# A change to a kernel

A Trainium2 kernel in raw Bass. Each change is traced through the code before it is run; then its result is given, and at the end why.

## The inputs

From the reference program:

~~~python
D_MODEL = 1024
BATCH = 1
SEQ = 256
DEPTH = 2
CTX_LEN = 256
GRID_W = 64
MLA_HEADS = 8
QK_NOPE_DIM = 64
QK_ROPE_DIM = 32
QK_HEAD_DIM = QK_NOPE_DIM + QK_ROPE_DIM
V_HEAD_DIM = 64
Q_LORA_RANK = 256
KV_LORA_RANK = 128
MLA_OUT = MLA_HEADS * V_HEAD_DIM
CONV_DIM = 512
CONV_K = 3
IN_SPLITS = [Q_LORA_RANK,
             Q_LORA_RANK + KV_LORA_RANK,
             Q_LORA_RANK + KV_LORA_RANK + QK_ROPE_DIM,
             Q_LORA_RANK + KV_LORA_RANK + QK_ROPE_DIM + CONV_DIM,
             Q_LORA_RANK + KV_LORA_RANK + QK_ROPE_DIM + 2 * CONV_DIM]
D_IN = Q_LORA_RANK + KV_LORA_RANK + QK_ROPE_DIM + 3 * CONV_DIM
KV_COL_START = Q_LORA_RANK
KV_COL_END = Q_LORA_RANK + KV_LORA_RANK + QK_ROPE_DIM
MIX_WIDTH = MLA_OUT + CONV_DIM
D_FF = 2816
N_MOD = 9
ROPE_BASE = 10000.0
EPS = 1e-6
Q_BLOCK = 128
ATTN_SCALE = 1.0 / math.sqrt(QK_HEAD_DIM)
HEAD_DIM = 64
ROPE_THETA = 10000.0
NEG_INF = -1e30
NA_HEADS = 8
NA_WIN_H = 8
NA_WIN_W = 16
DIFF_HEADS = 4
SWA_BLOCK = 128
def setup_inputs(seed=0):
    out = dict(first_inputs(seed))
    for name, value in second_inputs(seed + 1).items():
        if name != "x":
            out[name + "_2"] = value
    return out
def setup_inputs(seed=0):
    import zlib
    import numpy as np
    out = dict(_drawn_inputs(seed))
    spreads = {}
    factors = {'ctx': 3.274,
     'b_ada': 2.979,
     'q_norm_w': 8.0,
     'kv_norm_w': 8.0,
     'norm1_g_2': 5.319,
     'norm2_g_2': 4.097,
     'na_rpb_2': 8.0,
     'diff_lambda_2': 4.436,
     'diff_subln_g_2': 4.998,
     'swa_sink_2': 8.0}
    for name, (base, spread) in spreads.items():
        noise = np.random.default_rng([zlib.crc32(name.encode()), seed]).standard_normal(out[name].shape)
        drawn = base * np.exp(spread * noise) if base else spread * noise
        out[name] = __import__('jax').numpy.asarray(drawn.astype(out[name].dtype))
    for name, factor in factors.items():
        out[name] = (out[name] * factor).astype(out[name].dtype)
    return out
~~~

## The kernel

This version passes the check below. Parts that the changes do not touch are left out, as marked.

~~~python
from contextlib import ExitStack
from functools import lru_cache
import concourse.bass as bass
import numpy as np
from concourse import mybir
F32 = mybir.dt.float32
F32R = mybir.dt.float32r
U32 = mybir.dt.uint32
BF16 = mybir.dt.bfloat16
ALU = mybir.AluOpType
ACT = mybir.ActivationFunctionType
AX = mybir.AxisListType.X
P = 128
D = 1024
KC = D // P
TL, TC = 256, 256
# ... lines 17 to 28 left out
TILES = 4
# ... lines 30 to 38 left out
HD = 64
# ... lines 40 to 42 left out
PH, NKEYS, TOPK = 8, 128, 16
# ... lines 44 to 49 left out
SLOTS = 8
UNIT = 2048
# ... lines 52 to 54 left out
BLOCK = 16
GROUP = 8
# ... lines 57 to 78 left out
    out += [("odd_in", 5, UNIT), ("odd_v", 1, UNIT), ("odd_out", 4, UNIT)] + peer(1)
    return out
ORDER = {0: (3, 2, 0, 1), 1: (0, 1)}
PICKED = 3
DENSE = {0: 3 * P, 1: TL}
# ... lines 84 to 89 stand in the diff
    tile, between, blocks = (16, 2, DENSE[0] // BLOCK) if l == 0 else (28, 4, DENSE[1] // BLOCK)
    first = tile * len(ORDER[l])
    tiles = [range(j * tile, j * tile + tile) for j in range(len(ORDER[l]))]
    gates = [range(first + b * between, first + b * between + between) for b in range(blocks)]
    return tiles, gates, range(first + blocks * between, NKEYS)
# ... lines 95 to 97 left out
def routing_panels(l):
    tiles, gates, rest = routing_units(l)
    keys, picks, up, p = [0], {}, {}, 4
    for j, units in enumerate(tiles):
        for i, n in enumerate(units):
            if i == keys_at(l, j) and j + 1 < len(tiles):
# ... lines 104 to 115 left out
def picked_places():
    tiles, gates, rest = routing_units(0)
# ... lines 118 to 121 left out
def picked_unit(place):
    kind, k, c = place
    tiles, gates, rest = routing_units(0)
# ... lines 125 to 128 left out
def rest_picks():
    return [kind for kind, _, _ in picked_places()].index("rest")
# ... lines 131 to 134 left out
def row_buffer(q):
    if q < rest_picks():
        b = q % (ROW_BUFFERS + 1)
        return b if b < ROW_BUFFERS else 2 * ROW_BUFFERS
    if q < SLOT_PICKS:
        k = q - rest_picks()
# ... lines 141 to 145 left out
    before = [k for k in range(q) if row_buffer(k) == row_buffer(q)]
    return (before[-1] if before else None), len(before)
@lru_cache(maxsize=None)
def gathered_behind(q):
    before = row_before(q)[0]
    if q >= SLOT_PICKS:
        return 0 if before is None else 1 if before < SLOT_PICKS else picked_step(before) + 1
    if before is None:
        return 18 if row_buffer(q) <= 2 * ROW_BUFFERS else gathered_behind(rest_picks() + 2 * ROW_BUFFERS - 1)
    return min(picked_unit(picked_places()[before]) + 2, NKEYS - 1)
# ... lines 156 to 162 stand in the diff
    return len(split_beside(0)) if l == 1 else 0
def half_of(units, q):
    k = len(units) // 2
    return units[q * k:q * k + k]
def pool_splits(l, gates, n):
    before = 0 if l == 0 else NKEYS - len(split_beside(0))
    return before + n + 1 - sum(u <= n for u in split_beside(l))
def beside_units(name, slot):
    n_in, n_out = BESIDE[name]
    if slot >= FC:
        n, k, of = n_out, slot - FC + 1, BESIDE_OUT
    else:
        n, k, of = n_in, slot, BESIDE_IN
    return n * k // of - n * (k - 1) // of if 1 <= k <= of else 0
class Plan:
    def __init__(self):
        self.panel0, self.unit0, self.key_unit, self.up_unit, self.loads = {}, {}, {}, {}, []
        self.in_unit, self.out_unit, self.mod_unit, self.mod_read = {}, {}, {}, {}
        self.panels = self.units = 0
# ... lines 182 to 203 left out
        for l, name in ((0, "even"), (1, "odd")):
# ... lines 205 to 214 left out
            tiles = routing_units(l)[0]
            for j in range(len(tiles)):
                self.key_unit[l, j] = self.use(name, f"peer_keys_{l}", 0, UNIT, 16 + keys[j] + 3)
                first = 0 if j == 0 else tiles[j - 1][keys_at(l, j - 1)] // 2
# ... lines 219 to 261 left out
    for first, last, width in PAIR_BLOCKS:
# ... lines 263 to 271 left out
def build(nc, d, out_dram, stop=None):
    plan = Plan()
    lay, n_params = param_layout()
    with ExitStack() as ctx:
        sb = lambda name, shape: ctx.enter_context(nc.sbuf_tensor(name, shape, F32))
        sem = lambda name: ctx.enter_context(nc.semaphore(name))
# ... lines 278 to 282 left out
        ring, ring_at = placed("weight_ring", [P, SLOTS, UNIT])
# ... lines 284 to 286 left out
        ring_low = high_low("weight_ring_low", [P, SLOTS, UNIT], ring_at)
# ... lines 288 to 301 left out
        gates_dram = nc.dram_tensor("gates", [T // BLOCK, P, NKEYS * BLOCK], F32, kind="Internal").ap()
# ... lines 303 to 342 left out
        picked_done, picked_gelu, picked_turned = sem("picked_done"), sem("picked_gelu"), sem("picked_turned")
        rows_summed, first_rows, second_rows = sem("rows_summed"), sem("first_rows"), sem("second_rows")
        sums_turned = sem("sums_turned")
        squares_ready, root_ready, scaled_ready = sem("squares_ready"), sem("root_ready"), sem("scaled_ready")
        x_added, summed, inverse_ready, table_ready = sem("x_added"), sem("summed"), sem("inverse_ready"), sem("table_ready")
        normed = sem("normed")
        h_rounded, h_split = sem("h_rounded"), sem("h_split")
        up_rounded, up_split, up_split_dve = sem("up_rounded"), sem("up_split"), sem("up_split_dve")
# ... lines 351 to 367 left out
        keys_scored, keys_read, picks_ready = sem("keys_scored"), sem("keys_read"), sem("picks_ready")
# ... lines 369 to 371 left out
        gates_stored = [sem(f"gates_stored{b}") for b in range(2)]
        gates_loaded = [sem(f"gates_loaded{b}") for b in range(2)]
# ... lines 374 to 496 left out
        def parts_order(name):
            pairs, before = parts_of(name)
# ... lines 499 to 522 left out
        up_high = high_low("up_high", [P, 3, D], params_at, lay["bias"][0])
# ... lines 524 to 560 left out
        def gates_in(l, g):
            return gate_first[g % 2] if l == 0 else gate_rest[:, g % 2, 0:DENSE[1] // BLOCK]
# ... lines 563 to 593 left out
        def weight_unit(name, s, k):
            if name[:3] == "ffn":
                return plan.in_unit[name][k]
            first = dict(mix="in_{}", even="even_in", odd="odd_in", peer="peer_q_{}")[name.split("_")[0]]
# ... lines 598 to 659 left out
        def turns_before(name, i):
            jobs, dsts, subs = job_lists[name]
            pairs = range(len(subs), len(jobs) // 2)
# ... lines 663 to 726 left out
        def _(sp):
            first = lay["ident"][0]
            sp.dma_start(params[:, first:], d["params"][:, first:]).then_inc(params_loaded, 16)
            sp.dma_start(x[:, :, LAT], d["x"]).then_inc(x_loaded, 16)
            sp.dma_start(x[:, :, CTX], d["ctx"]).then_inc(x_loaded, 16)
            names = [name for _, name, _ in stages]
            last_panel = [last for *_, last in plan.loads]
            def load(u):
                _, stream, index, w, _ = plan.loads[u]
                if u - SLOTS in plan.mod_read:
                    sp.wait_ge(mod_units_read, plan.mod_read[u - SLOTS])
                elif u >= SLOTS:
                    sp.wait_ge(panel_done, last_panel[u - SLOTS])
                sp.dma_start(ring[:, u % SLOTS, 0:w], d[stream][index]).then_inc(slot_full[u % SLOTS], 16)
            def peer_loads(name, l, t):
                nt, b0, t0, p0 = t // P, at[name]["peer"], at[name]["ptile"], plan.panel0[name]
                t = DENSE[l]
                e0, blocks, stored0 = b0 * NKEYS, t // BLOCK, b0 * DENSE[0] // BLOCK
                gates, up = routing_units(l)[1], routing_panels(l)[2]
                gelu_out, gate_tile = gelu_parts[l], gate_tiles[l]
                def store_gelu(m):
                    sp.wait_ge(gelu_ready, e0 + 2 * m + 2)
                    sp.dma_start(gelu_dram[m, :, :, 0:t], gelu_out[:, m % 2, :, 0:t]).then_inc(gelu_stored[m % 2], 16)
                def store_gates(b):
                    sp.wait_ge(gates_copied, 4 * (stored0 + b + 1))
                    sp.dma_start(gates_dram[b], gate_tile[:, b % 2].rearrange("p f k -> p (f k)")).then_inc(gates_stored[b % 2], 16)
                def load_gelu(m):
# ... lines 754 to 761 stand in the diff
                    load(u)
                pair_of = {plan.up_unit[l, j]: j for j in range(PAIRS)}
                kept = 0
                down0 = plan.unit0[f"down_{l}"]
                for u in range(plan.up_unit[l, 0] + SLOTS, down0 + SLOTS):
                    if u == down0 and l == 1:
                        sp.wait_ge(picks_ready, t0 + nt)
                        load_gelu(0)
                        load_gelu(1)
                    load(u)
                    if u - SLOTS in pair_of:
                        j = pair_of[u - SLOTS]
                        store_gelu(j)
                        while kept < blocks and gates[kept][-1] < 2 * (j + (kept == blocks - 1)):
                            store_gates(kept)
# ... lines 777 to 797 stand in the diff
                    if m + SLOTS < PAIRS:
                        load(down0 + SLOTS + m)
                    sp.wait_ge(hidden_ready, e0 + 2 * (m + 1) + 2)
                    load_gelu(m + 5)
# ... lines 802 to 808 stand in the diff
                if u == plan.in_unit["ffn1_0"][2]:
                    sp.dma_start(params[:, 0:first], d["params"][:, 0:first]).then_inc(tables_loaded, 16)
                if u == plan.in_unit["ffn1_1"][2]:
                    sp.wait_ge(mod_units_read, sum(BESIDE["ffn1_0"] + BESIDE["ffn2_0"]))
                    sp.dma_start(cond_rows, d["cond_rows"]).then_inc(cond_rows_loaded, 16)
                if u == plan.unit0["even_in"]:
                    sp.wait_ge(mod_units_read, len(plan.mod_read))
                    sp.dma_start(param("bias"), d["bias"]).then_inc(bias_loaded, 16)
                if u == plan.in_unit["ffn2_1"][0] and "final1" in names:
                    sp.wait_ge(normed, at["mix_1"]["normed"])
                    sp.dma_start(x[:, :, CTX], d["ctx_2"]).then_inc(ctx2_loaded, 16)
# ... lines 820 to 826 left out
            if stop is None:
                sp.wait_ge(result_ready, 1)
            else:
                for e in passed:
                    sp.wait_ge(passed[e], len(stages))
            sp.dma_start(out_dram, h[:, :, LAT]).then_inc(out_stored, 16)
            sp.wait_ge(out_stored, 16)
# ... lines 834 to 839 left out
        def _(pe):
# ... lines 841 to 849 left out
            def first_products(name, s, blocks):
# ... lines 851 to 864 left out
                for bank, k, j0, cols in blocks:
                    pe.wait_ge(in_split, r0 + k + 1)
                    slot = weight_unit(name, s, k) % SLOTS
# ... lines 868 to 887 left out
            def mods_stage(name, s):
# ... lines 889 to 891 left out
                for kc in range(KC):
                    if kc == FIRST_SUMS:
                        pe.wait_ge(squares_ready, KC)
# ... lines 895 to 903 left out
            def keep_busy(bank, n):
                for _ in range(n):
                    mm(ps[bank][:, 0:TL], ident, param("cos1"), start=True, stop=True)
# ... lines 907 to 912 left out
            def sum_squares(bank, srcs, cols, q0):
                for k, src in enumerate(srcs):
                    pe.wait_ge(squares_ready, q0 + k + 1)
                    i = mm(ps[bank][:, 0:cols], ones[:], src, start=k == 0, stop=k == len(srcs) - 1)
                i.then_inc(panel_done, 1)
            def sums(name, s, k):
                q, t = at[name]["square"] + k, s.get("t", TL)
                pe.wait_ge(squares_ready, q + 1)
# ... lines 921 to 927 left out
            def joined_sums(name):
# ... lines 929 to 932 left out
                for last in (False, True):
                    if last:
                        keep_busy(s["scale_bank"], t // TL)
                        pe.wait_ge(squares_ready, q + KC)
                    else:
                        pe.wait_ge(squares_added, at[name]["joined"] + KC - 2)
                    for tt in range(t // P):
                        i = mm(ps[s["sum_bank"]][:, tt:tt + 1], squares_of(name, s, 0)[:, tt * P:tt * P + P], ones[:, 0:1],
                               start=not last and tt == 0, stop=last, skip_group_check=True)
                    i.then_inc(summed, 1)
                keep_busy(s["scale_bank"], 2)
            def pooled_sums(name):
# ... lines 945 to 950 stand in the diff
                        pe.wait_ge(squares_pooled, POOLED)
                    for tt in range(T // P):
                        i = mm(ps[s["sum_bank"]][:, tt:tt + 1], squares_of(name, s, k)[:, tt * P:tt * P + P], ones[:, 0:1],
                               start=k == KC - 2 and tt == 0, stop=k == KC - 1, skip_group_check=True)
                    i.then_inc(summed, 1)
            def norm_stage(name, s):
# ... lines 957 to 962 left out
                keep_busy(s["sum_bank"], 3 if s.get("t", TL) == TL else 5)
            def ffn_stage(name, s):
                t, f0, o0, r0 = s["t"], at[name]["ffn"] * FC, at[name]["ffn"] * KC, at[name]["rounds"]
                def gate_up(u, f):
                    pe.wait_ge(pair_free, f0 + f + 3)
                    pe.wait_ge(in_split, r0 + f + 1)
                    for m in range(2):
                        for kc in range(KC):
                            w = slice((m * KC + kc) * P, (m * KC + kc + 1) * P)
# ... lines 972 to 996 left out
            def out_product(name, t):
                b0, order, high = at[name]["parts"], parts_order(name), parts_high[name]
                late = len(parts_of(name)[0][max(parts_of(name)[0])])
                def product(dc, places):
                    slot = proj_unit(name, dc) % SLOTS
# ... lines 1002 to 1097 left out
            def h_projections(name, s, specs, p=0):
# ... lines 1099 to 1104 left out
                for k, j0, cols in specs:
                    pe.wait_ge(bank_free, f0 + p - 3)
                    pe.wait_ge(in_split, r0 + k + 1)
                    slot = weight_unit(name, s, k) % SLOTS
# ... lines 1109 to 1115 left out
            def value_rows(name, s, k0, width, p, tiles, half=None, bank0=None):
# ... lines 1117 to 1119 left out
                for tt in tiles:
                    pe.wait_ge(bank_free, f0 + p + tt - 3)
                for k in range(k0, k0 + KC // per):
                    pe.wait_ge(in_split, r0 + k + 1)
                    slot = weight_unit(name, s, k) % SLOTS
# ... lines 1125 to 1186 left out
            def peer_stage(name, s):
                l, t, f0 = s["l"], s["t"], at[name]["free"]
                t0, r0 = at[name]["ptile"], at[name]["rtile"]
# ... lines 1190 to 1192 left out
                blocks, e0, g0 = t // BLOCK, b0 * NKEYS, b0 * DENSE[0] // BLOCK
                tiles, gates, rest = routing_units(l)
                down_high = down_highs[l]
                def key_scores(j):
                    u, tt = plan.key_unit[l, j], ORDER[l][j]
                    full(u)
                    if j:
                        pe.wait_ge(keys_scored, 4 * (t0 + j))
# ... lines 1201 to 1230 left out
                def up(n):
                    slot = plan.up_unit[l, n // 2] % SLOTS
# ... lines 1233 to 1243 left out
                def down(n):
                    m, k = n // 2, n % 2
                    pe.wait_ge(hidden_ready, e0 + n + 1)
                    pe.wait_ge(down_split if k else down_split_dve, e0 // 2 + m + 1)
# ... lines 1248 to 1253 left out
                    for dc in (2, 3, 4, 5, 7, 6, 0, 1):
                        if n == 0 and dc in UP_BANKS:
                            pe.wait_ge(gelu_ready, e0 + NKEYS - {1: 0, 0: 1, 6: 2}[dc])
# ... lines 1257 to 1262 left out
                def rows_product(n, half):
                    m, k, slot, high, low = down_parts(n)
# ... lines 1265 to 1269 left out
                def chunk_product(n, dc):
                    m, k, slot, high, low = down_parts(n)
# ... lines 1272 to 1281 left out
                def last_pair():
                    pe.wait_ge(hidden_ready, e0 + NKEYS)
                    pe.wait_ge(down_split_dve, e0 // 2 + PAIRS)
                    pe.wait_ge(down_split, e0 // 2 + PAIRS)
# ... lines 1286 to 1299 left out
                    pe.wait_ge(picked_done, 2 * SLOT_PICKS)
# ... lines 1301 to 1324 left out
                pe.wait_ge(gates_copied, 4 * (g0 + blocks))
# ... lines 1326 to 1337 left out
        def _(act):
            A = nc.scalar.activation
            def round_unit(name, s, k):
# ... lines 1341 to 1346 left out
                A(unit_high(name, k), ring[:, u % SLOTS, :], ACT.Copy).then_inc(in_rounded, 1)
            def square(name, s, k):
# ... lines 1349 to 1362 left out
                A(squares_of(name, s, k)[:, 0:t], x[:, kc, 0:t], ACT.Square).then_inc(squares_ready, 1)
# ... lines 1364 to 1369 left out
            def norm_stage(name, s):
                t, tiles = s.get("t", TL), slice(0, s.get("t", TL) // P)
# ... lines 1372 to 1374 left out
                if s["before"] != "mods":
                    act.wait_ge(summed, at[name]["summed"] + s["sums"])
                    A(square_sum[:, tiles], ps[s["sum_bank"]][:, tiles], ACT.Sqrt, bias=eps[:, 0:1], scale=1.0 / D).then_inc(root_ready, 1)
# ... lines 1378 to 1392 left out
            def ffn_stage(name, s):
                t, f0, p0 = s["t"], at[name]["ffn"] * FC, plan.panel0[name]
                o0, q0 = at[name]["ffn"] * KC, p0 + 2 * FC
                def round_out(v):
# ... lines 1397 to 1403 left out
                    A(out_part(v), ring[:, u % SLOTS, 0:FH * P], ACT.Copy).then_inc(out_rounded, 1)
# ... lines 1405 to 1449 left out
            def round_proj(name, dc):
# ... lines 1451 to 1454 left out
                A(proj_weights(name, dc), ring[:, u % SLOTS, dc % 2 * D:dc % 2 * D + D], ACT.Copy).then_inc(proj_rounded, 1)
# ... lines 1456 to 1464 left out
            def attention(name):
# ... lines 1466 to 1493 left out
                def square_sub(i):
                    act.wait_ge(rows_ready, i + 1)
                    q = step_at(i)[1]
                    wait_for(act, sub_squared, 2 * (i // 4) + q)
                    A(sub_square, sub_rows[:, i // 4, q, :], ACT.Square, accum_out=sub_root[:, i // 4, q:q + 1])\
                        .then_inc(sub_squared, 1)
                pairs, before = parts_of(name)
                first = 4 * min(pairs) + 3
                exp(0)
                exp(1)
                for i in range(n + 5):
                    if i < n:
                        copy_turned(i)
                    if i + 2 < n:
                        exp(i + 2)
# ... lines 1509 to 1513 left out
                    if before and first <= i < first + len(before):
                        act.wait_ge(conv_ready, at[name]["conv"] + 1)
                        round_part(name, before[i - first])
                    if n - 5 <= i < n - 3:
                        round_proj(name, i - n + 5)
                    for p in range(ns, n // 4):
                        if i == back_slot(p):
                            copy_inverses(p)
                        if i == back_slot(p) + 3:
                            for kc in pairs.get(p - ns, ()):
# ... lines 1524 to 1529 left out
            def mix_stage(name, s):
# ... lines 1531 to 1533 left out
                for c, (src, cols, p) in enumerate(((mla_cq[:, 0], t, 0), (mla_cq[:, 1], t, 1), (mla_ckv, T, 2))):
                    act.wait_ge(bank_free, f0 + p + 1)
                    A(mla_sq[:, c, 0:cols], src[:, 0:cols], ACT.Square).then_inc(squares_ready, 1)
# ... lines 1537 to 1553 left out
                for tt in range(4):
                    act.wait_ge(panel_done, plan.panel0[name] + 28 + tt + 1)
                    A(mla_v[:, tt, :], ps[(28 + tt) % BANKS][:, :], ACT.Copy).then_inc(values_copied, 1)
# ... lines 1557 to 1563 left out
            def peer_stage(name, s):
                l, t, t0, p0 = s["l"], s["t"], at[name]["ptile"], plan.panel0[name]
                t, b0 = DENSE[l], at[name]["peer"]
                blocks, e0, g0 = t // BLOCK, b0 * NKEYS, b0 * DENSE[0] // BLOCK
                keys, picked, up, behind = routing_panels(l)
                tiles, gates, rest = routing_units(l)
                gelu_out, gate_tile, down_high = gelu_parts[l], gate_tiles[l], down_highs[l]
                def round_up(n):
                    u = plan.up_unit[l, n // 2]
                    act.wait_ge(slot_full[u % SLOTS], 16 * (u // SLOTS + 1))
                    if n >= 3:
                        act.wait_ge(panel_done, p0 + 16 + up[n - 3] + 1)
                    A(up_high[:, n % 3, :], ring[:, u % SLOTS, n % 2 * D:n % 2 * D + D], ACT.Copy).then_inc(up_rounded, 1)
                def gelu(n):
                    act.wait_ge(panel_done, p0 + 16 + up[n] + 1)
                    wait_for(act, gelu_stored[n // 2 % 2], 16 * (b0 * PAIRS // 2 + n // 4))
# ... lines 1580 to 1587 stand in the diff
                    b = q // 2
                    if q % 2 == 0:
                        wait_for(act, gates_stored[b % 2], 16 * (g0 // 2 + b // 2))
                    for c in range(2 * (q % 2), 2 * (q % 2) + 2):
                        act.wait_ge(gates_done, 4 * (g0 + b) + c + 1)
                        A(gate_tile[:, b % 2, :, 4 * c:4 * c + 4], ps[KEY_BANK + c][:, :].rearrange("p (t k) -> p k t", k=P),
# ... lines 1594 to 1609 left out
                copy_keys(0)
                for j, units in enumerate(tiles):
                    tt = ORDER[l][j]
                    for i, n in enumerate(units):
                        gelu(n)
                        if l == 0 and j == 0 and i == 2:
                            copy_rows()
# ... lines 1617 to 1625 stand in the diff
                    A(routed[:, :, tt * P:tt * P + P], ps[TURN_BANK][:, 0:3 * P].rearrange("p (a b) -> p a b", b=P),
                      ACT.Copy).then_inc(routed_copied, 1)
                for b in range(blocks):
                    for q in range(2 * b, 2 * b + 2):
                        if l == 0 and q == 0:
                            weigh_marks(0)
                        for n in half_of(gates[b], q % 2):
                            gelu(n)
                        if l == 0 and q + 1 < 2 * blocks:
                            weigh_marks(q + 1)
                        copy_gates(q)
                for n in rest[:-2]:
                    gelu(n)
                if l == 0:
                    for b in range(2):
                        act.wait_ge(gates_stored[b], 16 * blocks // 2)
                ud, q0 = plan.unit0[f"down_{l}"], p0 + 16 + behind
                def round_pair(m):
# ... lines 1644 to 1647 left out
                    for k in (1, 0):
                        A(down_high[:, m % 2, k, :], ring[:, u % SLOTS, k * D:k * D + D], ACT.Copy).then_inc(down_rounded, 1)
                def round_hidden(m, k):
                    act.wait_ge(hidden_made, e0 + 2 * m + k + 1)
# ... lines 1652 to 1659 left out
                for m in range(1, PAIRS):
# ... lines 1661 to 1664 left out
                    if l == 0 and m == 1:
                        act.wait_ge(picked_done, SLOT_PICKS)
# ... lines 1667 to 1693 left out
        def _(dve):
# ... lines 1695 to 1698 left out
            def take_rounds(name, rounds, first=0):
                for k, r in enumerate(rounds, first):
# ... lines 1701 to 1703 left out
                    tiles = lambda ap: ap.rearrange("p (j c) b -> p j c b", j=TILES)
                    V.tensor_tensor(tiles(mods[:, chunks, :]),
                                    ps[5 + m % 2][:, :].rearrange("p (c j r) -> p j c r", j=TILES, r=32)[:, :, :, 0:2],
                                    tiles(spread(bias_all[:, chunks], 2, 2)), ALU.add).then_inc(mods_ready, 1)
            def mods_stage(name, s):
# ... lines 1709 to 1712 left out
                V.tensor_tensor(h[:, 0, :], h[:, 0, :], h[:, 1, :], ALU.add).then_inc(squares_ready, KC)
# ... lines 1714 to 1739 left out
            def add_biases(units, first, last):
                dve.wait_ge(mod_units_read, units)
# ... lines 1742 to 1753 left out
            def second_gains():
# ... lines 1755 to 1760 left out
                part = h[:, KC - 1, 0:2 * HD]
# ... lines 1762 to 1764 left out
                V.tensor_reduce(lam_tmp[:, 0:2], part.rearrange("p (a b) -> p a b", a=2), AX, ALU.add).then_inc(lam_sums, 1)
# ... lines 1766 to 1773 left out
            def round_second(name, s):
                u = weight_unit(name, s, 1)
                dve.wait_ge(slot_full[u % SLOTS], 16 * (u // SLOTS + 1))
                V.tensor_copy(unit_high(name, 1), ring[:, u % SLOTS, :]).then_inc(second_rounded, 1)
# ... lines 1778 to 1789 left out
            def norm_stage(name, s):
                t, tiles = s.get("t", TL), s.get("t", TL) // P
                r = ps[s["scale_bank"]][:, 0:t]
                first = s["before"] == "mods"
                if "next" in s:
                    round_second(*s["next"])
                if not first:
                    dve.wait_ge(root_ready, at[name]["root"] + 1)
                    V.reciprocal(norm_scale[:, 0:tiles], square_sum[:, 0:tiles]).then_inc(inverse_ready, 1)
# ... lines 1799 to 1826 left out
            def join_squares(name, k):
                if name in norm_of and 1 <= k < KC - 1:
                    name, s = norm_of[name]
                    t, total = s.get("t", TL), squares_of(name, s, 0)
                    dve.wait_ge(squares_ready, at[name]["square"] + k + 1)
                    wait_for(dve, squares_added, at[name]["joined"] + k - 1)
                    V.tensor_tensor(total[:, 0:t], total[:, 0:t], squares_of(name, s, k)[:, 0:t], ALU.add).then_inc(squares_added, 1)
            def ffn_stage(name, s):
                t, f0, p0 = s["t"], at[name]["ffn"] * FC, plan.panel0[name]
                o0 = at[name]["ffn"] * KC
                def split_out(v):
                    slot = plan.out_unit[name][v] % SLOTS
# ... lines 1839 to 1890 left out
            def split_proj(name, dc):
                slot, w = proj_unit(name, dc) % SLOTS, slice(dc % 2 * D, dc % 2 * D + D)
# ... lines 1893 to 1902 left out
            def attention(name, beside_first_scores=lambda: None):
# ... lines 1904 to 1945 left out
                    V.tensor_tensor(dsts[p - ns], ps[6 + p % 2][:, LAT], rows_of(name)[:, p % 2].rearrange("p a b -> p (a b)"), ALU.mult)\
                        .then_inc(pairs_scaled, 1)
                def scale_sub(q):
                    for t in range(2):
                        o = V.tensor_scalar(sub_rows[:, q, t, :], sub_rows[:, q, t, :], sub_root[:, q, t:t + 1], None, ALU.mult)
                    o.then_inc(sub_scaled, 1)
                pairs, before = parts_of(name)
                first = 4 * min(pairs) + 3
                for i in range(3):
                    maximum(i)
                beside_first_scores()
                for i in range(n + 5):
                    if i % 2 and 4 * ns <= i < n:
                        inverses(i)
                    if i + 3 < n:
# ... lines 1961 to 1970 left out
                    if before and first + 2 <= i < first + 2 + len(before):
                        split_part(name, before[i - first - 2])
                    if n - 3 <= i < n - 1:
                        split_proj(name, i - n + 3)
                    for p in range(ns, n // 4 - 1):
                        if i == back_slot(p) + 4:
                            for kc in pairs.get(p - ns, ()):
# ... lines 1978 to 2103 left out
            def peer_stage(name, s):
                l, t, t0, p0 = s["l"], s["t"], at[name]["ptile"], plan.panel0[name]
# ... lines 2106 to 2113 left out
                b0, e0, r0 = at[name]["peer"], at[name]["peer"] * NKEYS, at[name]["rtile"]
                blocks, g0 = DENSE[l] // BLOCK, b0 * DENSE[0] // BLOCK
                gates, behind = routing_units(l)[1], routing_panels(l)[3]
                picked_at = {place: q for q, place in enumerate(picked_places())} if l == 0 else {}
                def picked_product(q):
                    dve.wait_ge(rows_gathered[row_buffer(q)], 16 * (row_before(q)[1] + 1))
                    row = picked_row(q).rearrange("p (a b) -> p a b", a=KC)
                    V.scalar_tensor_tensor(row, row, 1.0, picked_h, ALU.mult, ALU.mult, accum_out=picked_acts[:, q:q + 1])\
                        .then_inc(picked_done, 1)
                def picked_added(q):
# ... lines 2124 to 2126 left out
                    if k == 0:
                        dve.wait_ge(picked_gelu, 1)
                        link(V.tensor_tensor(picked_acts, picked_acts, pick_gates, ALU.mult))
                        V.tensor_scalar(picked_sum, row, picked_acts[:, 0:1], None, ALU.mult).then_inc(picked_done, 1)
                    else:
                        dve.wait_ge(picked_done, q)
                        V.scalar_tensor_tensor(picked_sum, row, picked_acts[:, k:k + 1], picked_sum, ALU.mult, ALU.add)\
                            .then_inc(picked_done, 1)
                def make_rows():
                    dve.wait_ge(rows_half, 2)
                    for k in range(2):
                        part = picked_h[:, 4 * k:4 * k + 4, :]
                        i = V.tensor_tensor(part, part, ps[KEY_BANK + 2 + k][:, :].rearrange("p (a b) -> p a b", a=4), ALU.add)
# ... lines 2140 to 2145 stand in the diff
                        if ("tile", j, passed_by[0]) in picked_at:
                            picked_product(picked_at["tile", j, passed_by[0]])
                        passed_by[0] += 1
                    for _ in range(2):
                        beside_routing()
                    dve.wait_ge(keys_scored, 4 * (t0 + j + 1))
# ... lines 2152 to 2179 left out
                    for first, last, width in PAIR_BLOCKS:
                        sums = cand[:, :, at16:at16 + (last - first) * width].rearrange("p h (a b) -> p h a b", b=width)
                        i = V.tensor_tensor(sums, spread(v[:, :, 0, first:last], 3, width), spread(v[:, :, 1, 0:width], 2, last - first), ALU.add)
                        if first == 0:
                            i.then_inc(keys_read, 1)
                        at16 += (last - first) * width
                    link(i)
                    top16(each(f16, PH), each(fi16, PH), each(cand, PH), each(cand2, PH))
                    V.tensor_tensor(soft, f16, f16[:, :, 0:1].to_broadcast([P, PH, TOPK]), ALU.subtract).then_inc(softmax_in, 1)
# ... lines 2189 to 2191 left out
                    link(V.tensor_scalar(mask_u, mask_u.bitcast(F32), -1.0, None, ALU.add))
                    link(V.tensor_tensor(second_u, fi16, mask_u, ALU.bitwise_and))
                    steps.count(V.tensor_copy(places[:, 1], second_u))
                    link(V.tensor_tensor(places[:, 0], fi16, second_u, ALU.subtract))
                    idx = i16f.rearrange("p (h m) k -> p h m k", m=2)
# ... lines 2197 to 2203 stand in the diff
                    beside_routing()
                    dve.wait_ge(softmax_out, t0 + j + 1)
                    link(V.tensor_reduce(soft_sum, soft, AX, ALU.add))
                    link(V.reciprocal(soft_inv, soft_sum))
# ... lines 2208 to 2215 left out
                def marks(q):
                    wait_for(dve, gates_done, 4 * g0 + 2 * (q - 1))
                    tokens = slice(q * SUB, q * SUB + SUB)
                    every = spread(turn_iota, 1, SUB)
                    V.tensor_tensor(second_mark[:, q % 2], every, spread(routed[:, 1, tokens], 2, P), ALU.is_equal)
                    first = first_mark[:, q % 2]
                    V.tensor_tensor(first, every, spread(routed[:, 0, tokens], 2, P), ALU.is_equal).then_inc(marks_ready, 1)
                    if l == 0:
# ... lines 2224 to 2240 stand in the diff
                ud, q0 = plan.unit0[f"down_{l}"], p0 + 16 + behind
                def weigh(m):
                    for k in range(2):
                        n = 2 * m + k
                        g = n // GROUP
                        if n % GROUP == 0:
                            dve.wait_ge(gates_loaded[g % 2], 32 * (b0 * (NKEYS // GROUP // 2) + g // 2 + 1))
# ... lines 2248 to 2250 left out
                        V.tensor_tensor(hidden, hidden, gates_in(l, g)[:, :, n % GROUP, :], ALU.mult).then_inc(hidden_made, 1)
                def split_hidden(m, k):
                    dve.wait_ge(hidden_rounded, e0 + 2 * m + k + 1)
                    high, low = hidden_parts(l, m, k)
                    subtract(low, gelu_in(l, m, k), high).then_inc(hidden_ready, 1)
                def split_down(m):
                    slot = (ud + m) % SLOTS
                    dve.wait_ge(down_rounded, e0 + 2 * m + 2)
                    subtract(ring_low[:, slot, 0:D], ring[:, slot, 0:D], down_highs[l][:, m % 2, 0, :]).then_inc(down_split_dve, 1)
                ends = [q for place, q in picked_at.items() if place[0] == "rest"]
# ... lines 2261 to 2312 left out
        def _(pool):
            G = nc.gpsimd
            steps = Steps(pool, pool_step)
            def mix_stage(name, s):
# ... lines 2317 to 2326 left out
                for k, src, dst in ((0, dict(b=-1), dict(a=1)), (2, dict(a=1), dict(b=-1))):
                    for c, n in segments:
                        part = conv_part[:, 0:TL - 1]
# ... lines 2330 to 2336 left out
            def peer_stage(name, s):
                l, b0 = s["l"], at[name]["peer"]
                e0 = b0 * NKEYS
                def gather(q):
                    before, n = row_before(q)
                    pool.wait_ge(index_ready, 1)
                    if before is not None:
                        pool.wait_ge(picked_done, before + 1)
                    elif row_buffer(q) > 2 * ROW_BUFFERS:
                        for b in range(2):
                            pool.wait_ge(gates_stored[b], 16 * (DENSE[0] // BLOCK) // 2)
# ... lines 2348 to 2351 left out
                for n in range(NKEYS):
                    if n not in beside:
                        slot = plan.up_unit[l, n // 2] % SLOTS
                        w = slice(n % 2 * D, n % 2 * D + D)
                        pool.wait_ge(up_rounded, e0 + n + 1)
# ... lines 2357 to 2362 left out
                for m in range(PAIRS):
                    slot = (ud + m) % SLOTS
                    pool.wait_ge(down_rounded, e0 + 2 * m + 1)
# ... lines 2366 to 2372 left out
                if l == 0:
                    after, norm = norm_of[name]
                    total = squares_of(after, norm, 0)
                    for k in range(1, POOLED + 1):
                        pool.wait_ge(squares_ready, at[after]["square"] + k + 1)
# ... lines 2378 to 2399 left out
def lay_out(a):
    def pairs(w):
# ... lines 2402 to 2467 left out
    part = {}
    part["norm_w"], part["b_ada"], part["b_mod"] = feature(a["norm_w"]), feature(a["b_ada"]), feature(a["b_mod_2"])
    both = [np.stack([a["c" + suffix][0], a["c_ctx" + suffix]]) for suffix in ("", "_2")]
# ... lines 2471 to 2511 left out
~~~

## The check

Each version is built for the chip and then run in the instruction-level simulator with its race detector on. The run must end, and the outputs must be finite and agree with the reference within bounds. A version can fail by a data race, a semaphore race, a deadlock, NaN or inf, wrong values, a read of memory that it has not written, or a refusal by the build. The simulator fills memory that was never written with NaN and refuses most reads of bytes that still belong to an earlier tile.

## Change 1, to the kernel above

~~~diff
--- before.py
+++ after.py
@@ -84,6 +84,7 @@
 SLOT_PICKS = PH * TOPK
 TILE_PLACES = {1: (3, 4, 6, 8, 9, 11, 13, 15), 2: (0, 1, 3, 4, 6, 8, 9, 11, 13, 15), 3: (0, 1, 3, 4, 6, 8, 9, 11, 13, 15)}
 ROW_BUFFERS, LATE_BUFFERS = 3, 3
+TILE_SPLITS = [15, 17, 19, 21, 42, 44, 46, 48]
 POOLED = 5
 @lru_cache(maxsize=None)
 def routing_units(l):
@@ -156,7 +157,7 @@
 @lru_cache(maxsize=None)
 def split_beside(l):
     tiles, gates, rest = routing_units(l)
-    return [units[-1] for units in gates] if l == 1 else list(rest[1:-2:2])
+    return TILE_SPLITS + [units[-1] for units in gates] if l == 1 else list(rest[1:-2:2])
 def unit_behind(p):
     return p // 2 + 2 if p <= 4 else p // 2 + 1 if p >= 8 else None
 def splits_before(l):
@@ -754,8 +755,8 @@
                     sp.wait_ge(gelu_stored[m % 2], 16 * (b0 * PAIRS // 2 + m // 2 + 1))
                     dst = gelu_nears[l] if m % 4 < 2 else gelu_far
                     sp.dma_start(dst[:, m % 2, :, 0:t], gelu_dram[m, :, :, 0:t]).then_inc(gelu_loaded[m % 4], 16)
-                def load_gates(g, half):
-                    part = slice(half * blocks // 2, (half + 1) * blocks // 2)
+                half_blocks = [slice(half * blocks // 2, (half + 1) * blocks // 2) for half in range(2)]
+                def load_gates(g, part):
                     src = gates_dram[part, :, g * GROUP * BLOCK:(g + 1) * GROUP * BLOCK].rearrange("b s k -> s b k")
                     sp.dma_start(gates_in(l, g)[:, part].rearrange("p b f k -> p b (f k)"), src).then_inc(gates_loaded[g % 2], 16)
                 for u in range(plan.unit0[f"peer_q_{l}"], plan.up_unit[l, 0] + SLOTS):
@@ -777,21 +778,28 @@
                             kept += 1
                             if kept == blocks:
                                 gates_kept = j
+                                if l == 1:
+                                    sp.dma_start(gates_in(l, 0)[:, blocks - 2:blocks], gate_tile[:, :, 0:GROUP, :]).then_inc(gates_loaded[0], 16)
+                                    for b in range(2):
+                                        sp.wait_ge(gates_stored[b], 16 * (stored0 + blocks - 2) // 2)
+                                    load_gates(0, slice(0, blocks - 2))
                         for half in range(2):
-                            if kept == blocks and j == gates_kept + half + (1 if l == 1 else 2):
+                            if l == 0 and kept == blocks and j == gates_kept + half + 2:
                                 for b in range(2):
-                                    sp.wait_ge(gates_stored[b], 16 * (stored0 + (blocks if l == 0 or half else blocks // 2)) // 2)
-                                load_gates(0, half)
-                                if l == 0:
-                                    sp.wait_ge(picked_done, rest_picks())
-                                    load_gelu(half)
+                                    sp.wait_ge(gates_stored[b], 16 * (stored0 + blocks) // 2)
+                                load_gates(0, half_blocks[half])
+                                sp.wait_ge(picked_done, rest_picks())
+                                load_gelu(half)
                 sp.wait_ge(panel_done, p0 + 16 + up[NKEYS - 1] + 1)
                 load_gelu(2)
                 load_gelu(3)
                 if l == 0:
                     sp.wait_ge(picked_done, SLOT_PICKS)
-                load_gates(1, 0)
-                load_gates(1, 1)
+                if l == 1:
+                    for b in range(2):
+                        sp.wait_ge(gates_stored[b], 16 * (stored0 + blocks) // 2)
+                for half in half_blocks:
+                    load_gates(1, half)
                 sp.wait_ge(hidden_ready, e0 + 2)
                 load_gelu(4)
                 for m in range(PAIRS - 5):
@@ -802,7 +810,7 @@
                     g = (m + 6) // 4
                     if (m + 6) % 4 < 2 and 2 <= g < NKEYS // GROUP:
                         sp.wait_ge(hidden_made, e0 + GROUP * (g - 1))
-                        load_gates(g, (m + 6) % 4)
+                        load_gates(g, half_blocks[(m + 6) % 4])
             u = 0
             while u < len(plan.loads) and plan.loads[u][0] in names:
                 name = plan.loads[u][0]
@@ -945,6 +953,8 @@
                 name, s = norm_of[name]
                 q = at[name]["square"]
                 for k in (KC - 2, 0, KC - 1):
+                    if k != KC - 1:
+                        keep_busy(s["scale_bank"], 1)
                     if k:
                         pe.wait_ge(squares_ready, q + k + 1)
                     else:
@@ -1580,8 +1590,8 @@
                     A(gelu_out[:, n // 2 % 2, n % 2, 0:t], ps[UP_BANKS[n % 3]][:, 0:t], ACT.Gelu).then_inc(gelu_ready, 1)
                     if n + 3 < NKEYS:
                         round_up(n + 3)
-                def copy_keys(tt):
-                    for b in range(4):
+                def copy_keys(tt, banks=range(4)):
+                    for b in banks:
                         act.wait_ge(panel_done, p0 + 16 + keys[tt] + b + 1)
                         A(sc[:, 4 * b:4 * b + 4, :].rearrange("p a b -> p (a b)"), ps[KEY_BANK + b][:, :], ACT.Copy).then_inc(keys_scored, 1)
                 def copy_gates(q):
@@ -1617,9 +1627,12 @@
                         if i == len(units) * 3 // 4:
                             act.wait_ge(softmax_in, t0 + j + 1)
                             A(soft, soft, ACT.Exp).then_inc(softmax_out, 1)
-                            if j + 1 < len(tiles):
+                            if l == 0 and j + 1 < len(tiles):
                                 act.wait_ge(keys_read, t0 + j + 1)
                                 copy_keys(j + 1)
+                        if l == 1 and j + 1 < len(tiles) and i in (22, 23):
+                            act.wait_ge(keys_read, t0 + j + 1)
+                            copy_keys(j + 1, range(2 * i - 44, 2 * i - 42))
                     if j not in picked:
                         continue
                     act.wait_ge(panel_done, p0 + 16 + picked[j] + 1)
@@ -2140,6 +2153,11 @@
                     i.then_inc(rows_made, 1)
                 def subtract(dst, src, high):
                     return V.tensor_tensor(dst, src, high.bitcast(F32), ALU.subtract)
+                def split_up(n):
+                    slot = plan.up_unit[l, n // 2] % SLOTS
+                    w = slice(n % 2 * D, n % 2 * D + D)
+                    dve.wait_ge(up_rounded, e0 + n + 1)
+                    subtract(ring_low[:, slot, w], ring[:, slot, w], up_high[:, n % 3, :]).then_inc(up_split_dve, 1)
                 for j, tt in enumerate(ORDER[l]):
                     dense, passed_by = not (l == 0 and tt == PICKED), [0]
                     def beside_routing():
@@ -2197,7 +2215,11 @@
                     for m in range(2):
                         link(V.tensor_tensor(same[:, :, :, :], spread(places[:, m], 2, TOPK), spread(pick_table[:, m], 1, PH), ALU.is_equal))
                         beside_routing()
+                        if l == 1:
+                            split_up(TILE_SPLITS[4 * j + 2 * m])
                         link(V.tensor_tensor(keyed[:, :, :, :], same[:, :, :, :], spread(idx[:, :, m, :], 3, TOPK), ALU.mult))
+                        if l == 1:
+                            split_up(TILE_SPLITS[4 * j + 2 * m + 1])
                         if m == 0 and j - (l == 0) > 0:
                             dve.wait_ge(routed_copied, r0 + j - (l == 0))
                         link(V.tensor_reduce(picks[:, m], keyed.rearrange("p h a k -> p h k a"), AX, ALU.add))
@@ -2224,17 +2246,12 @@
                         return
                     dve.wait_ge(marks_ready, 2 * g0 + q + 1)
                     V.tensor_tensor(first, first, spread(routed[:, 2, tokens], 2, P), ALU.mult).then_inc(marks_weighted, 1)
-                def split_up(n):
-                    slot = plan.up_unit[l, n // 2] % SLOTS
-                    w = slice(n % 2 * D, n % 2 * D + D)
-                    dve.wait_ge(up_rounded, e0 + n + 1)
-                    subtract(ring_low[:, slot, w], ring[:, slot, w], up_high[:, n % 3, :]).then_inc(up_split_dve, 1)
                 marks(0)
                 for q in range(2 * blocks):
                     if q + 1 < 2 * blocks:
                         marks(q + 1)
                     if l == 1 and q % 2 == 0:
-                        split_up(split_beside(l)[q // 2])
+                        split_up(split_beside(l)[len(TILE_SPLITS) + q // 2])
                     if l == 0:
                         for c in range(1 + q % 2):
                             picked_product(picked_at["half", q, c])
~~~

### Trace

1. The hunks in order.
 - Constants: adds `TILE_SPLITS`, eight units.
 - `split_beside(1)` grows to 24 entries. It feeds `pool_splits` and the `up_split_dve` counts.
 - SP: `load_gates` takes a slice instead of a half index.
 - SP, layer 1: blocks 14 and 15 of group 0 go straight from `gate_tile` to `gates_in(1, 0)`. Blocks 0 to 13 come from `gates_dram`. The `gates_stored` wait for the last blocks moves behind `load_gelu(2)` and `load_gelu(3)`.
 - SP tail: `load_gates(g, half_blocks[...])`.
 - PE `pooled_sums`: a `keep_busy` on `s["scale_bank"]` before the waits of k = 6 and k = 0.
 - ACT: `copy_keys` takes banks. In layer 1 it runs at i = 22 and i = 23.
 - DVE: `split_up` is defined earlier, is called four times per tile in layer 1, and the block index is shifted by 8.

2. Unit ranges for layer 1. tile = 28, between = 4 and blocks = 256 // 16 = 16. Tiles are 0..27 and 28..55, gates 56..119, rest 120..127. The conditional binds as `(TILE_SPLITS + [...]) if l == 1 else ...`, so layer 0 is unchanged. The list is 15, 17, 19, 21, 42, 44, 46, 48, 59, 63, ..., 119, ascending. DVE issues j=0 m=0: 15, 17; m=1: 19, 21; j=1: 42, 44, 46, 48; then `split_beside(l)[8 + q // 2]`, which is 59 at q=0, 91 at q=16 and 119 at q=30. DVE order matches list order. Pool's `if n not in beside` skips these, and `pool_splits` subtracts them. The PE wait inside `up` is left out.

3. Can DVE and ACT block each other in tile 0? Split 15 needs `up_rounded` e0+16, which comes from `round_up(15)` after `gelu(12)`. Before that, from `copy_keys(0)` on, ACT has only gelus. Split 21 needs `round_up(21)` after `gelu(18)`, which needs units 15 and 17 split, and both are earlier on DVE. At i = 21 ACT waits `softmax_in`, which DVE raised before the splits. DVE reaches its `softmax_out` wait only after all four splits. There is no cycle. In tile 1, split 48 needs `gelu(45)`, which needs 42 and 44. The `routed_copied` wait follows split 44 and is met after `gelu(27)`. No cycle there either.

4. Is `up_high[:, n % 3]` safe for the new DVE reader? ACT overwrites it in `round_up(n + 3)`, after the panel of up(n). That panel can complete only once PE has consumed the split of n, provided that `up` waits on the DVE count as it does for 59. The ring slot is reloaded only after `panel_done` of its last panel. `ring_low` is written by DVE after `up_rounded`, behind `slot_full`, behind the old panel. The operands are in SBUF as before, and `e0`, `plan` and `subtract` exist at the new definition point.

5. `copy_keys(1, ...)`: i = 22 gives range(0, 2) and i = 23 gives range(2, 4). All four banks are copied once, in order, so `keys_scored` still gains 4. `keys_read` ≥ t0+1 guards `sc`. DVE's wait for 4·(t0+2) is met after i = 23, and its own work ahead of that wait needs nothing from those copies. Layer 0 keeps the old spot.

6. Direct gate load. The while condition admits block 14 when 115 < 2j, so j = 58, and block 15 when 119 < 2(j+1), so j = 59. `store_gates(15)` has waited `gates_copied` ≥ 4·(24+16) = 160, so both halves of `gate_tile` hold blocks 14 (index 0) and 15 (index 1). The source `[:, :, 0:8, :]` is [128, 2, 8, 16], and the destination is blocks 14:16 of a [128, 16, 8, 16] view. Key order agrees with the DRAM slice 0:128 of (f k). Both sides are F32, because the SP store to an F32 DRAM tensor does not cast.

7. Is the wait 16·(24+14)//2 = 304 ambiguous, with stores 14 and 15 already in flight on the same semaphores? The Trainium skill's DMA page warns that early completions of a later DMA can fill a shared count. Here ACT waited `gates_stored[0]` ≥ 16·(12+7) = 304 before copying block 14, and `store_gates(14)` waits on that copy. The earlier store had therefore landed before the later one was issued, and block 15 is alike. That question is closed by `wait_for(act, gates_stored[b % 2], ...)`.

8. `gates_loaded[0]` gains 16 + 16 = 32 for group 0, as DVE's wait expects. Group 2 is issued after `hidden_made`, so nothing mixes. `gate_rest[:, 0]` is filled at j = 59, slightly earlier than before. All gate copies are finished by then, so any marks under it are dead. Group 1 waits for 16·40//2 = 320 before reading every block. Layer 0 keeps j = `gates_kept` + 2 + half and the same slices.

9. `load_gelu(2)` and `load_gelu(3)` now run in layer 1 without a wait for the stores of blocks 14 and 15 or for the direct read of `gate_tile`. That matters only if `gelu_far` overlaps `gate_tiles[1]`. The placement is left out, so this stays a moderate risk.

10. `pooled_sums`. Trip one is k = KC-2 = 6. The new line `keep_busy(s["scale_bank"], 1)` issues `mm(ps[bank][:, 0:TL], ident, param("cos1"), start=True, stop=True)` before `pe.wait_ge(squares_ready, q + 7)`. What is in that bank? `down` runs over dc in (2, 3, 4, 5, 7, 6, 0, 1), eight chunks of 384 columns in layer 0, so every PSUM bank holds a chunk of the layer's output. The scale bank is one of them. Its columns 0:256 stay live until DVE has added the chunk to x.

11. Which wait orders that read before the new write? In `joined_sums` the same kind of filler comes in the `last` trip, after `squares_added` ≥ joined + KC-2. In `pooled_sums`, trip k = 0 follows the k = 6 wait, which means seven chunks have been squared and so read. Trip k = 6 has no printed wait ahead of it. `last_pair` waits on `hidden_ready`, `down_split` and `down_split_dve`, and a further printed wait is on `picked_done`. None of these says that DVE has read the final sums, which exist only after the last down products. PE issues in order and would overwrite the bank at once. Lines 1286 to 1337 are left out and could hold a wait on DVE's additions, but nothing printed needs one there.

12. By PSUM rules this is a PE write against a VectorE read of the same bank and quadrants. The Trainium skill's PSUM page calls that a collision and asks for a semaphore per bank. If it landed first, the sums would also be replaced by filler.

13. Weighing. The splits, key copies and gate loads are consistent in counts and order. The exposed access is the first `keep_busy` in `pooled_sums`, ahead of the wait that would cover it. Next comes the possible overlap of `gelu_far`. The forecast is a data race on the scale bank, held loosely because the lines before the call are not printed.

Verdict before the run: it fails with a data race (chance of passing: 48 in 100).

### Result

The version failed with a data race.

~~~text
PsumBankConflict: PSUM bank conflict (core 0): PE WRITE(bank5) and the earlier DVE READ(bank5) both use PSUM bank 5, partitions 0-31, and nothing orders them: the earlier instruction is DVE instruction #3012 and engine PE is only synchronized with DVE instructions through #3004.
Prior Instruction I-39592 : DVE TensorScalarPtr out=[dt.float32@x_set+2816:[[4096, 128], [1, 256]]] in=[dt.float32@bank5_set+256:[[512, 128], [1, 256]], dt.float32@mods_set+379:[[480, 128], [1, 1]], dt.float32@x_set+2816:[[4096, 128], [1, 256]]] op0=AluOpType.mult reverse0=False op1=AluOpType.add reverse1=False apply_transpose=False is_tensor_scalar_addr=False is_scalar_tensor_tensor=True is_tensor_tensor_scan=False negate_second_output=False  update:S[x_added]++1
Current Instruction I-20580 :  PE Matmult out=[dt.float32@bank5_set:[[512, 128], [1, 256]]] in=[dt.float32@params_set+3423:[[5343, 128], [1, 256]], dt.float32@params_set+4911:[[5343, 128], [1, 128]]] start_tensor_calc=True stop_tensor_calc=True tile_size=(128, 128) tile_position=(0, 0) 
~~~

## Trying a fix

Steps 10 and 11 found this: the filler that `pooled_sums` issues at k = 6 overwrites bank5, and nothing orders it behind DVE #3012, which reads that bank for `x_added`: PE is synchronized only through #3004. Let both fillers follow `squares_ready` at q + 7; the k = 0 trip already does.

~~~diff
--- before.py
+++ after.py
@@ -954,6 +954,6 @@
                 q = at[name]["square"]
                 for k in (KC - 2, 0, KC - 1):
-                    if k != KC - 1:
-                        keep_busy(s["scale_bank"], 1)
+                    if k == 0:
+                        keep_busy(s["scale_bank"], 2)
                     if k:
                         pe.wait_ge(squares_ready, q + k + 1)
~~~

Both fillers now follow the wait for seven squares, whose inputs are chunks that DVE has already added, and still precede the wait on `squares_pooled`. This holds if bank 5's chunk is among those seven, which is likely since `down` places it fourth. The filler raises no semaphore. The layer 1 edits run later and may hide a second fault, above all a possible overlap of `gelu_far` with `gate_tiles[1]`. Chance of passing: 72 in 100.

The patched version passed the check.

The run confirms that filler matmuls issued after the k = 6 wait meet no conflict; the patched version was not run on a chip. The patch cures the fault but gives up the filler ahead of that wait, which the change had added. "overwrites bank5" is too broad: the filler writes columns 0:256, the named read takes 256:512. That seven squares cover bank 5's chunk was guessed from left-out lines.

## Why change 1 failed

The deciding rule comes from the message and the Trainium skill's PSUM page: two engines may not access one bank and 32-partition quadrant at once, whatever the columns. Before the change, no filler stood ahead of the k = 6 wait in `pooled_sums`. That page measured TensorE writes against VectorE reads, disjoint columns included, as raising `PSUM_COLLISION` with wrong data read. A chip is therefore exposed whenever the two overlap in time; this kernel was not run on one.

The trace in hindsight. The trace's forecast was right. Step 11 decided it: "Trip k = 6 has no printed wait ahead of it."

Step 10's 384 columns are `DENSE[0]`, the dense tokens; the lines that would show the width of `down`'s products are left out. The DVE instruction reads bank 5 from +256 for 256 elements, so the chunk that is added reaches column 512. Step 10 names only columns 0:256 as live, but the named read lies outside them.

The result settles the doubt about the left-out lines among 1286 to 1337: no wait there orders the filler behind the addition that the message names. Step 4 rested on the unseen wait in `up`, and step 9 on unseen placement. The repair touches neither and the patched version keeps both, so the overlap of `gelu_far` that step 9 thought possible raised no report in the simulator.

To carry over. When a filler matmul is moved or added ahead of a wait on PE, find the last read or write of its bank by another engine and the wait that orders it. By the PSUM page, accesses to other columns in the same bank and quadrant count too.
